# A change to a kernel

A Trainium2 kernel in Tile. Each change is traced through the code before it is run; then its result is given, and at the end why.

## The inputs

From the reference program:

~~~python
D_MODEL = 2048
BATCH = 1
SEQ = 256
DEPTH = 1
N_MIXERS = 2
GRID_W = 64
N_HEADS = 16
HEAD_DIM = D_MODEL // N_HEADS
WIN_H_MAX = 8
WIN_W = 16
CONV_WIDTH = 31
D_FF = 4 * D_MODEL
N_CONV_LAYERS = (DEPTH + N_MIXERS - 1) // N_MIXERS
N_NA_LAYERS = DEPTH // N_MIXERS
NORM_EPS = 1e-5
CHUNK = 64
HEAD_DIM_2 = 128
N_HEADS_SB = 8
N_HEADS_FOX = 8
W_SB = N_HEADS_SB * HEAD_DIM_2
W_FOX = N_HEADS_FOX * HEAD_DIM_2
MIX_WIDTH = W_SB + W_FOX
IN_COLS = 3 * W_SB + 3 * W_FOX + N_HEADS_FOX
D_FF_2 = 4 * D_MODEL
Q_BLOCK = 128
EPS = 1e-6
_drawn_inputs = setup_inputs
def setup_inputs(seed=0):
    out = dict(first_inputs(seed))
    for name, value in second_inputs(seed + 1).items():
        if name != "x":
            out[name + "_2"] = value
    return out
def setup_inputs(seed=0):
    import zlib
    import numpy as np
    out = dict(_drawn_inputs(seed))
    spreads = {}
    factors = {'norm_mix_g': 3.879,
     'norm_ffn_g': 2.925,
     'conv_b_pw1': 3.34,
     'conv_ln_g': 3.372,
     'conv_ln_b': 3.562,
     'conv_b_dw': 5.631,
     'conv_b_pw2': 5.415}
    for name, (base, spread) in spreads.items():
        noise = np.random.default_rng([zlib.crc32(name.encode()), seed]).standard_normal(out[name].shape)
        drawn = base * np.exp(spread * noise) if base else spread * noise
        out[name] = __import__('jax').numpy.asarray(drawn.astype(out[name].dtype))
    for name, factor in factors.items():
        out[name] = (out[name] * factor).astype(out[name].dtype)
    return out
~~~

## The kernel

This version passes the check below. Parts that the changes do not touch are left out, as marked.

~~~python
from contextlib import ExitStack
import concourse.bass as bass
import concourse.tile as tile
from concourse import mybir
from concourse._compat import with_exitstack
from concourse.masks import make_identity
F32 = mybir.dt.float32
F32R = mybir.dt.float32r
AF = mybir.ActivationFunctionType
ALU = mybir.AluOpType
AX = mybir.AxisListType
PSUM = bass.MemoryType.PSUM
P = 128
T = 256
D = 2048
FF = 8192
KT = 31
PAD = 15
NB = 16
HD = 128
# ... lines 21 to 27 stand in the diff
@with_exitstack
def kernel_body(
    ctx, tc, x, norm_mix_g, norm_ffn_g, final_norm_g, w_pw1, b_pw1, w_dw, b_dw,
    ln_g, ln_b, w_pw2, b_pw2, ffn_up, ffn_down, g_attn, w_in, b_f, g_out_sb,
    g_out_fox, w_out, g_mlp, w_up2, w_down2, g_final, out,
):
    nc = tc.nc
    x, out = x[0], out[0]
    norm_mix_g, norm_ffn_g, g_attn, g_mlp = (a[0] for a in (norm_mix_g, norm_ffn_g, g_attn, g_mlp))
    w_pw1, b_pw1, w_dw, b_dw, ln_g, ln_b, w_pw2, b_pw2 = (
        a[0] for a in (w_pw1, b_pw1, w_dw, b_dw, ln_g, ln_b, w_pw2, b_pw2))
    ffn_up, ffn_down, w_in, w_out, w_up2, w_down2 = (
        a[0] for a in (ffn_up, ffn_down, w_in, w_out, w_up2, w_down2))
    g_out_sb, g_out_fox = g_out_sb[0], g_out_fox[0]
    const = ctx.enter_context(tc.tile_pool(name="const", bufs=1))
    wpool = ctx.enter_context(tc.tile_pool(name="wpool", bufs=3))
    xpool = ctx.enter_context(tc.tile_pool(name="xpool", bufs=7))
    work = ctx.enter_context(tc.tile_pool(name="work", bufs=6))
    small = ctx.enter_context(tc.tile_pool(name="small", bufs=2))
    psum = ctx.enter_context(tc.tile_pool(name="psum", bufs=2, space=PSUM))
    def ps2(shape, name):
        return psum.tile(shape, F32, tag="ps2", name=name, bufs=2)
    def ps1(shape, name):
        return psum.tile(shape, F32, tag="ps1", name=name, bufs=4)
    def wk(shape, name):
        return work.tile(shape, F32, tag="wk", name=name)
    def xt_tile(name):
        return xpool.tile([P, 4, 2, T], F32R, tag="xt", name=name)
    state = {}
    ident = const.tile([P, P], F32, name="ident")
    ones = const.tile([P, P], F32, name="ones")
    ones_c = const.tile([P, P], F32, name="ones_c")
# ... lines 60 to 62 left out
    col = const.tile([P, 4], F32, name="col")
    vt = const.tile([P, 176], F32, name="vt")
    wd = const.tile([P, NB, 32], F32, name="wd")
    bf16c = const.tile([16, 1], F32, name="bf16c")
    gcomb = const.tile([P, NB], F32, name="gcomb")
    res = const.tile([P, 2, D], F32, name="res")
    one_c, eps1_c, eps2_c, zero_c = (col[:, i:i + 1] for i in range(4))
    G_MIX, G_FFN, G_ATTN, G_MLP, G_FIN, B_DW, LN_G, LN_B = (16 * i for i in range(8))
    B_PW1, G_SB, G_FOX = 128, 160, 168
    def vcol(base, i):
        return vt[:, base + i:base + i + 1]
    def bcast_rows(v, name):
        t = xpool.tile([P, D], F32, tag="xt", name=name)
        nc.scalar.dma_start(out=t, in_=bass.AP(tensor=v.tensor, offset=v.offset, ap=[[0, P], [1, D]]))
        return t
# ... lines 78 to 81 left out
    def load(i):
        srcs, lo = steps[i][0]
        raw = wpool.tile([P, D], F32, tag="raw", name=f"raw{i}")
# ... lines 85 to 89 left out
    def split(i):
        srcs, eng = steps[i][0]
        raw = raws.pop(i)
# ... lines 93 to 100 left out
    def defer(n, fn):
        pending.append([n, fn])
# ... lines 103 to 132 left out
    mm = nc.tensor.matmul
# ... lines 134 to 136 left out
    def transpose_chunk(src, h, c, gain, dst):
        pt = ps1([P, 4, P], f"pt{h}{c}")
        for k in range(4):
            nc.tensor.transpose(pt[:, k, :], src[:, k * P:(k + 1) * P], ident)
        xf = wk([P, 4, P], "xf")
        g = gain[:, 4 * c:4 * c + 4].unsqueeze(2).to_broadcast([P, 4, P])
        nc.vector.tensor_tensor(out=xf, in0=pt, in1=g, op=ALU.mult)
        split_act(xf, dst[:, :, 0, h * P:(h + 1) * P], dst[:, :, 1, h * P:(h + 1) * P])
    def newton(r, a, t):
        nc.vector.tensor_tensor(out=t, in0=r, in1=r, op=ALU.mult)
        nc.vector.tensor_tensor(out=t, in0=t, in1=a, op=ALU.mult)
        nc.vector.tensor_scalar(out=t, in0=t, scalar1=-0.5, scalar2=1.5, op0=ALU.mult, op1=ALU.add)
        nc.vector.tensor_tensor(out=r, in0=r, in1=t, op=ALU.mult)
    def rstd_of(ss, eps, name):
        a = small.tile([P, 2], F32, tag="rs_a", name="rs_a")
        t = small.tile([P, 2], F32, tag="rs_t", name="rs_t")
        r = small.tile([P, 2], F32, tag=name, name=name)
        nc.vector.tensor_reduce(out=a, in_=ss, axis=AX.X, op=ALU.add)
        nc.vector.tensor_scalar(out=a, in0=a, scalar1=1.0 / D, scalar2=eps, op0=ALU.mult, op1=ALU.add)
        nc.scalar.activation(out=t, in_=a, func=AF.Ln)
        nc.scalar.activation(out=r, in_=t, func=AF.Exp, scale=-0.5)
        newton(r, a, t)
        return r
    def sumsq(ss, h, c):
        junk = wk([P, 512], "junk")
        nc.scalar.activation(out=junk, in_=res[:, h, c * 512:(c + 1) * 512], func=AF.Square,
                             accum_out=ss[:, h, c:c + 1])
    def new_ss(name):
        return small.tile([P, 2, 4], F32, tag="ss", name=name, bufs=2)
    def ws_unit(ps, hi, lo, xt, kq, m0=0, nm=4):
        for m in range(nm):
            for k in range(4):
                wh, wl = hi[:, k, m * P:(m + 1) * P], lo[:, k, m * P:(m + 1) * P]
                o = ps[m]
                last = kq == 3 and k == 3
                if last:
                    mm(o[:, 0:T], wl, xt[:, k, 0, :], start=False, stop=False, skip_group_check=True)
                mm(o, wh, xt[:, k, :, :], start=(kq == 0 and k == 0), stop=last)
                if not last:
                    mm(o[:, 0:T], wl, xt[:, k, 0, :], start=False, stop=False, skip_group_check=True)
    def xs_unit(ps, hi, lo, xt, first, last):
        for h in range(2):
            tok = slice(h * P, (h + 1) * P)
            for k in range(4):
                xh, xl = xt[:, k, 0, tok], xt[:, k, 1, tok]
                mm(ps[h], xh, hi[:, k, :], start=(first and k == 0), stop=False)
                mm(ps[h], xh, lo[:, k, :], start=False, stop=False)
# ... lines 184 to 241 stand in the diff
        for b in (0, 2):
            nc.gpsimd.affine_select(out=fmask[:, b, :], in_=fmask[:, b, :], pattern=[[-1, P]],
                                    compare_op=ALU.is_ge, fill=NEG, base=0, channel_multiplier=1)
            nc.gpsimd.affine_select(out=smask[:, b, :], in_=smask[:, b, :], pattern=[[1, P]],
# ... lines 246 to 253 stand in the diff
    s_bc = p1.tile([P, T], F32, name="s_bc")
    delta = p1.tile([P, T], F32, name="delta")
    lnr = p1.tile([P, T], F32, name="lnr")
# ... lines 257 to 277 stand in the diff
    def stats(xs, last=False):
        sq = wk([P, T], "sq")
        nc.scalar.activation(out=sq, in_=xs, func=AF.Square)
        if not last:
            nc.gpsimd.tensor_tensor(out=acc1, in0=acc1, in1=xs, op=ALU.add)
            nc.gpsimd.tensor_tensor(out=acc2, in0=acc2, in1=sq, op=ALU.add)
# ... lines 284 to 338 stand in the diff
                                  (acc2, state.pop(("sq", 14)), state.pop(("sq", 15))))):
            for j, rr in enumerate(rows):
                mm(e[:, i, :], ones_c, rr, start=(j == 0), stop=(j == 2))
        nc.scalar.copy(delta, e[:, 0, :])
        a, t = wk([P, T], "ln_a"), wk([P, T], "ln_t")
        nc.vector.tensor_tensor(out=t, in0=delta, in1=delta, op=ALU.mult)
        nc.vector.scalar_tensor_tensor(out=a, in0=e[:, 1, :], scalar=EPS1, in1=t, op0=ALU.add, op1=ALU.subtract)
        nc.scalar.activation(out=t, in_=a, func=AF.Ln)
        nc.scalar.activation(out=lnr, in_=t, func=AF.Exp, scale=-0.5)
        newton(lnr, a, t)
        ys = [xt_tile(f"y{q}") for q in range(4)]
        for cb in range(NB):
            t = wk([P, T], "ln_x")
            nc.vector.tensor_tensor(out=t, in0=xs_t[:, cb, :], in1=delta, op=ALU.subtract)
            nc.vector.tensor_tensor(out=t, in0=t, in1=lnr, op=ALU.mult)
            y = wk([P, T], "ln_y")
            nc.scalar.activation(out=y, in_=t, func=AF.Silu, bias=vcol(LN_B, cb), scale=vcol(LN_G, cb))
            split_act(y, ys[cb // 4][:, cb % 4, 0, :], ys[cb // 4][:, cb % 4, 1, :])
        state["y"] = ys
    def stage1_group(gi):
        cbs = groups[gi]
        if len(cbs) == 2:
            for kq in range(4):
                c0 = cbs[0] * P
# ... lines 363 to 371 stand in the diff
                            wh, wl = hi[:, k, m * P:(m + 1) * P], lo[:, k, m * P:(m + 1) * P]
                            first = kq == 0 and k == 0
                            last = kq == 3 and k == 3
                            mm(ps[:, m, :], wh, xt[:, k, 0, :], start=first and m % 2 == 0, stop=False,
                               skip_group_check=True)
                            mm(ps[:, m, :], wh, xt[:, k, 1, :], start=False, stop=False, skip_group_check=True)
                            mm(ps[:, m, :], wl, xt[:, k, 0, :], start=False, stop=last, skip_group_check=True)
                    if kq == 3:
                        glu(gi, ps)
                        defer(2, lambda: conv(gi))
                step(unit, fn)
        else:
            for kq in range(2):
                c0 = cbs[0] * P
                unit = ([(8, 256, 0, w_pw1[kq * 1024:(kq + 1) * 1024, c0:c0 + P]),
                         (8, 256, P, w_pw1[kq * 1024:(kq + 1) * 1024, D + c0:D + c0 + P])], "p")
                def fn(hi, lo, kq=kq):
                    if kq == 0:
                        state["pw1"] = ps2([P, 4, T], f"pw1_{gi}")
                        state["dg", gi] = diags(gi)
                    ps = state["pw1"]
                    for m in range(2):
                        for k in range(8):
                            xt = state["xa"][(kq * 8 + k) // 4]
                            wh, wl = hi[:, k, m * P:(m + 1) * P], lo[:, k, m * P:(m + 1) * P]
                            o = ps[:, 2 * m, :]
                            mm(o, wh, xt[:, k % 4, 0, :], start=(kq == 0 and k == 0), stop=False)
                            mm(o, wh, xt[:, k % 4, 1, :], start=False, stop=False)
                            mm(o, wl, xt[:, k % 4, 0, :], start=False, stop=(kq == 1 and k == 7))
                    if kq == 1:
                        glu(gi, ps)
                        if gi == 7:
                            defer(1, lambda: conv(gi))
# ... lines 405 to 408 left out
    def post_chunk(c, ss, gain, xts, delay):
        for h in range(2):
            sumsq(ss, h, c)
        def tr():
            xt = xt_tile("xn")
# ... lines 414 to 419 left out
    def pw2():
        def evac(ps, c):
# ... lines 422 to 428 left out
            if c == 3:
                r = rstd_of(state["ss"], EPS1, "r1")
                r2 = small.tile([P, 2], F32, tag="rsq", name="rsq1")
# ... lines 432 to 435 left out
        for q, c in order:
            def fn(hi, lo, q=q, c=c):
# ... lines 438 to 443 left out
                ps = state["pp", c]
# ... lines 445 to 448 left out
    def ffn(w_u, w_d, tail):
        NG = FF // 512
        def up(g):
            for kq in range(4):
                def fn(hi, lo, kq=kq):
# ... lines 454 to 457 left out
                    if kq == 3:
                        act = xt_tile("act")
                        for i in range(2):
                            ps = pss[i]
# ... lines 462 to 469 left out
        def down(g):
            for c in range(4):
                def fn(hi, lo, c=c):
                    ps = [ps1([P, 512], f"dn{h}") for h in range(2)]
                    xs_unit(ps, hi, lo, state["act", g], True, True)
                    for h in range(2):
                        r = res[:, h, c * 512:(c + 1) * 512]
                        nc.vector.scalar_tensor_tensor(out=r, in0=ps[h], scalar=state["rsq"][:, h:h + 1], in1=r,
                                                       op0=ALU.mult, op1=ALU.add)
                    if g == NG - 1:
                        tail(c)
                    if c == 3:
                        state.pop(("act", g))
                step(unit_std(w_d, g * 512, c * 512), fn)
        up(0)
        for g in range(NG):
            if g + 1 < NG:
                up(g + 1)
            down(g)
    def ffn1_tail(c):
        if c == 0:
            state["ss"] = new_ss("ss2")
            state["xt"] = []
            nc.vector.tensor_tensor(out=gcomb, in0=vt[:, G_FIN:G_FIN + 16], in1=vt[:, G_ATTN:G_ATTN + 16], op=ALU.mult)
            state["row"] = bcast_rows(final_norm_g, "gfin1")
        post_chunk(c, state["ss"], gcomb, state["xt"], 1)
        if c == 3:
            state["r1"] = rstd_of(state["ss"], EPS1, "r1")
            state["after"] = second_norm
    def second_norm():
        r1, rowbc = state["r1"], state.pop("row")
        ss = new_ss("ss3")
        for c in range(4):
            for h in range(2):
                r = res[:, h, c * 512:(c + 1) * 512]
# ... lines 505 to 523 stand in the diff
        state["ap"] = ap
        wf = ap.tile([P, NB, 8], F32, name="wf")
        nc.scalar.dma_start(out=wf, in_=w_in[:, 6144:6152].rearrange("(k p) c -> p k c", p=P))
        state["wf"] = wf
    def forget_gate():
        ap, wf = state["ap"], state["wf"]
        pf = ps1([P, T], "pf")
        for kb in range(NB):
            rep = ap.tile([P, 16, 8], F32, tag="wfr", name="wfr", bufs=2)
            nc.vector.tensor_copy(rep, wf[:, kb, :].unsqueeze(1).to_broadcast([P, 16, 8]))
            wh = ap.tile([P, P], F32R, tag="wfh", name="wfh", bufs=2)
            wl = ap.tile([P, P], F32R, tag="wfl", name="wfl", bufs=2)
            split_act(rep.rearrange("p a b -> p (a b)"), wh, wl)
            xt = state["xt"][kb // 4]
            k = kb % 4
            mm(pf, wh, xt[:, k, 0, :], start=(kb == 0), stop=False)
            mm(pf, wh, xt[:, k, 1, :], start=False, stop=False)
            mm(pf, wl, xt[:, k, 0, :], start=False, stop=(kb == NB - 1))
        f = wk([16, T], "f_a")
        a = wk([16, T], "f_b")
        c16 = ap.tile([16, T], F32, name="c16")
        nc.vector.tensor_tensor(out=f, in0=pf[0:16, :], in1=state["rb"][0:16, 0, :], op=ALU.mult)
        nc.vector.tensor_scalar(out=f, in0=f, scalar1=bf16c, scalar2=None, op0=ALU.add)
        nc.scalar.activation(out=a, in_=f, func=AF.Abs)
        nc.scalar.activation(out=a, in_=a, func=AF.Exp, scale=-1.0)
        nc.scalar.activation(out=a, in_=a, func=AF.Ln, bias=one_c[0:16, :])
        nc.vector.scalar_tensor_tensor(out=f, in0=f, scalar=0.0, in1=a, op0=ALU.min, op1=ALU.subtract)
        nc.vector.memset(a, 1.0)
        nc.vector.tensor_tensor_scan(out=c16, data0=a, data1=f, initial=0.0, op0=ALU.mult, op1=ALU.add)
        state["c16"] = c16
# ... lines 554 to 560 stand in the diff
            def z_step(heads=heads, st=st):
                for h in heads:
                    z = ps1([P, 3, P], f"z{h}")
                    if kind == "fox":
                        hh = 4 * grp + h
                        lr = [wk([16, T], t) for t in ("lf", "rf")]
                        nc.vector.tensor_scalar(out=lr[0], in0=state["c16"], scalar1=ident[0:16, hh:hh + 1],
                                                scalar2=ident[0:16, 8 + hh:9 + hh], op0=ALU.mult, op1=ALU.subtract)
                        nc.vector.tensor_scalar(out=lr[1], in0=state["c16"], scalar1=ident[0:16, 8 + hh:9 + hh],
                                                scalar2=ident[0:16, hh:hh + 1], op0=ALU.mult, op1=ALU.add)
                        mm(z[:, 0, :], qT[:, h, 0:P], kT[:, h, 0:P], start=True, stop=False)
                        mm(z[:, 0, :], lr[0][:, 0:P], lr[1][:, 0:P], start=False, stop=True)
                        o = z[:, 1:3, :]
                        mm(o, qT[:, h, P:T], kT[:, h, :], start=True, stop=False)
                        mm(o, lr[0][:, P:T], lr[1], start=False, stop=True)
                        zm = ap.tile([P, 3, P], F32, tag="at", name="zm", bufs=6)
                        nc.vector.tensor_tensor(out=zm, in0=z, in1=fmask, op=ALU.add)
                        mx = small.tile([P, 2], F32, tag="mx", name="mx")
                        nc.vector.tensor_reduce(out=mx[:, 0:1], in_=zm[:, 0, :], axis=AX.X, op=ALU.max)
                        nc.vector.tensor_reduce(out=mx[:, 1:2], in_=zm[:, 1:3, :], axis=AX.XY, op=ALU.max)
                        nc.vector.tensor_scalar(out=mx, in0=mx, scalar1=-1.0, scalar2=None, op0=ALU.mult)
                        sm = small.tile([P, 2], F32, tag="sm", name="sm")
                        pe = ap.tile([P, 3, P], F32, tag="at", name="pe", bufs=6)
                        nc.scalar.activation(out=pe[:, 0, :], in_=zm[:, 0, :], func=AF.Exp, bias=mx[:, 0:1],
                                             accum_out=sm[:, 0:1])
                        nc.scalar.activation(out=pe[:, 1:3, :], in_=zm[:, 1:3, :], func=AF.Exp, bias=mx[:, 1:2],
                                             accum_out=sm[:, 1:2])
                        nc.vector.reciprocal(out=sm, in_=sm)
                        nc.vector.tensor_scalar(out=pe[:, 0, :], in0=pe[:, 0, :], scalar1=sm[:, 0:1], scalar2=None,
                                                op0=ALU.mult)
                        nc.vector.tensor_scalar(out=pe[:, 1:3, :], in0=pe[:, 1:3, :], scalar1=sm[:, 1:2], scalar2=None,
                                                op0=ALU.mult)
                        st["p", h] = pe
                    else:
                        mm(z[:, 0:2, :], kT[:, h, 0:P], qT[:, h, :], start=True, stop=True, skip_group_check=True)
                        mm(z[:, 2, :], kT[:, h, P:T], qT[:, h, P:T], start=False, stop=True, skip_group_check=True)
                        e = ap.tile([P, 3, P], F32, tag="at", name="e", bufs=6)
# ... lines 598 to 604 left out
            def mid_step(heads=heads, st=st):
                for h in heads:
# ... lines 607 to 611 left out
                        a = ap.tile([P, 3, P], F32, tag="at", name="pTs", bufs=6)
                        nc.scalar.copy(a, pt)
                    else:
                        z, e = st["z", h], st["e", h]
                        mm(z[:, 0:2, :], tri, e[:, 0:2, :], start=False, stop=True, skip_group_check=True)
                        mm(z[:, 2, :], tri, e[:, 2, :], start=False, stop=True, skip_group_check=True)
                        mm(z[:, 1, :], state["negones"], e[:, 2, :], start=False, stop=True, skip_group_check=True)
                        a = ap.tile([P, 3, P], F32, tag="at", name="a", bufs=6)
                        nc.scalar.activation(out=a, in_=z, func=AF.Exp)
                        nc.vector.tensor_tensor(out=a, in0=a, in1=smask, op=ALU.mult)
                    st["a", h] = a
            def av_step(heads=heads, st=st):
                o = ps1([P, 2, T], "o")
                for i, h in enumerate(heads):
# ... lines 626 to 630 left out
                    mm(o[:, i, :], v[:, 0, h * HD:(h + 1) * HD], b01, start=(i == 0), stop=True, skip_group_check=True)
                    mm(o[:, i, P:T], v[:, 1, h * HD:(h + 1) * HD], b2, start=False, stop=True, skip_group_check=True)
                sq = wk([P, 2, T], "osq")
                nc.scalar.activation(out=sq, in_=o, func=AF.Square)
                st["o"], st["sq"] = o, sq
            def norm_step(heads=heads, st=st):
                o, sq = st["o"], st["sq"]
                m = ps1([P, 2, T], "om")
                mm(m, state["ones_h"], sq, start=True, stop=True)
                l, r, t = wk([P, 2, T], "hl"), wk([P, 2, T], "hr"), wk([P, 2, T], "ht")
                nc.scalar.activation(out=l, in_=m, func=AF.Ln, bias=eps2_c)
                nc.scalar.activation(out=r, in_=l, func=AF.Exp, scale=-0.5)
                nc.vector.tensor_tensor(out=t, in0=r, in1=r, op=ALU.mult)
                nc.vector.scalar_tensor_tensor(out=t, in0=m, scalar=EPS2, in1=t, op0=ALU.add, op1=ALU.mult)
                nc.vector.tensor_scalar(out=t, in0=t, scalar1=-0.5, scalar2=1.5, op0=ALU.mult, op1=ALU.add)
                nc.vector.tensor_tensor(out=r, in0=r, in1=t, op=ALU.mult)
                for i, h in enumerate(heads):
                    g = vcol(G_FOX if kind == "fox" else G_SB, 4 * grp + h)
# ... lines 649 to 656 stand in the diff
            base = 0 if kind == "sb" else 3072
            for which in (0, 1):
                for kq in range(4):
                    def fn(hi, lo, kq=kq, which=which):
                        ap = state["ap"]
                        if kq == 0:
                            state["pj"] = [ps2([P, 2, 512], f"pj{i}") for i in range(2)]
                        pss = state["pj"]
                        ws_unit([pss[m // 2][:, m % 2, :] for m in range(4)], hi, lo, state["xt"][kq], kq)
                        if kq == 3:
                            dst = ap.tile([P, 4, T], F32, tag="qk", name=f"qk{which}", bufs=4)
                            rb = state["rb"][:, 1 - which:2 - which, :].to_broadcast([P, 2, T])
                            for i in range(2):
                                t = wk([P, 2, T], "q_t")
                                nc.scalar.copy(t, pss[i][:, :, T:2 * T])
                                nc.vector.tensor_tensor(out=t, in0=pss[i][:, :, 0:T], in1=t, op=ALU.add)
                                nc.vector.tensor_tensor(out=dst[:, 2 * i:2 * i + 2, :], in0=t, in1=rb, op=ALU.mult)
                            state["qk", gi, which] = dst
                            if gi == 0 and which == 0:
                                defer(1, forget_gate)
                    step(unit_std(w_in, kq * 512, base + 1024 * which + 512 * grp), fn)
            for kq in range(4):
                def fn(hi, lo, kq=kq):
                    ap = state["ap"]
                    if kq == 0:
                        state["pjv"] = [ps1([P, 512], f"pv{h}") for h in range(2)]
                    xs_unit(state["pjv"], hi, lo, state["xt"][kq], kq == 0, kq == 3)
                    if kq == 3:
                        v = ap.tile([P, 2, 512], F32, tag="v", name="v", bufs=2)
                        for h in range(2):
                            nc.scalar.activation(out=v[:, h, :], in_=state["pjv"][h], func=AF.Copy,
                                                 scale=state["rt"][:, h:h + 1])
                        mt = xt_tile("mt")
                        state["mt", gi] = mt
                        sts = attention(kind, grp, (state["qk", gi, 0], state["qk", gi, 1]), v, mt)
                        for n, s in zip((1, 2, 3, 4, 5, 6, 7, 8), sts):
                            defer(n, s)
                step(unit_std(w_in, kq * 512, base + 2048 + 512 * grp), fn)
        for gi, (kind, grp) in enumerate(GROUPS):
            proj(kind, grp, gi)
        rows = {0: 1024, 1: 1536, 2: 0, 3: 512}
        for c in range(4):
            for gi in range(3):
                def fn(hi, lo, gi=gi, c=c):
                    if gi == 0:
                        state["wo"] = [ps1([P, 512], f"wo{h}") for h in range(2)]
                    xs_unit(state["wo"], hi, lo, state["mt", gi], gi == 0, gi == 2)
                    if gi == 2:
                        for h in range(2):
                            r = res[:, h, c * 512:(c + 1) * 512]
                            nc.vector.tensor_tensor(out=r, in0=state["wo"][h], in1=r, op=ALU.add)
                step(unit_std(w_out, rows[gi], c * 512), fn)
        for c in range(4):
            def fn(hi, lo, c=c):
                ps = [ps1([P, 512], f"wo{h}") for h in range(2)]
                xs_unit(ps, hi, lo, state["mt", 3], True, True)
                for h in range(2):
                    r = res[:, h, c * 512:(c + 1) * 512]
                    nc.vector.tensor_tensor(out=r, in0=ps[h], in1=r, op=ALU.add)
                if c == 0:
                    state["ss"] = new_ss("ss4")
                    state["xt"] = []
                post_chunk(c, state["ss"], vt[:, G_MLP:G_MLP + 16], state["xt"], 1)
                if c == 3:
                    r = rstd_of(state["ss"], EPS2, "r1")
                    r2 = small.tile([P, 2], F32, tag="rsq", name="rsq2")
                    nc.vector.tensor_tensor(out=r2, in0=r, in1=r, op=ALU.mult)
                    state["rsq"] = r2
            step(unit_std(w_out, rows[3], c * 512), fn)
    def ffn2_tail(c):
        if c == 0:
            state["ss"] = new_ss("ss5")
            state["row"] = bcast_rows(g_final, "gfin2")
        rowbc = state["row"]
        for h in range(2):
            sumsq(state["ss"], h, c)
        for h in range(2):
            r = res[:, h, c * 512:(c + 1) * 512]
            nc.vector.tensor_tensor(out=r, in0=r, in1=rowbc[:, c * 512:(c + 1) * 512], op=ALU.mult)
        if c == 3:
            r = rstd_of(state["ss"], EPS2, "r1")
            for cc in range(2):
                for h in range(2):
                    v = res[:, h, cc * 1024:(cc + 1) * 1024]
                    if h == 0:
                        nc.scalar.activation(out=v, in_=v, func=AF.Copy, scale=r[:, h:h + 1])
                    else:
                        nc.vector.tensor_scalar(out=v, in0=v, scalar1=r[:, h:h + 1], scalar2=None, op0=ALU.mult)
                    eng = nc.sync if h == 0 else nc.scalar
                    eng.dma_start(out=out[h * P:(h + 1) * P, cc * 1024:(cc + 1) * 1024], in_=v)
    for gi in range(len(groups)):
# ... lines 748 to 750 left out
    mixer()
    ffn(w_up2, w_down2, ffn2_tail)
    first_ffn = steps[48][1]
    def opened(hi, lo):
        open_attention()
        ones_h = state["ap"].tile([P, P], F32, name="ones_h")
        nc.gpsimd.memset(ones_h, 1.0 / HD)
        negones = state["ap"].tile([P, P], F32, name="negones")
        nc.gpsimd.memset(negones, -1.0)
        state["ones_h"], state["negones"] = ones_h, negones
# ... lines 761 to 772 stand in the diff
        "conv_b_dw", "conv_ln_g", "conv_ln_b", "conv_w_pw2", "conv_b_pw2", "ffn_w_up", "ffn_w_down",
        "g_attn_2", "w_in_2", "b_f_2", "g_out_sb_2", "g_out_fox_2", "w_out_2", "g_mlp_2", "w_up_2",
        "w_down_2", "g_final_2"]
_OUTS = [((1, 256, 2048), "float32")]
def kernel(**inputs):
    import numpy as _np
    import concourse.bacc as _bacc
    import concourse.tile as _tile
    from concourse import mybir as _mybir
    from concourse.bass_utils import run_bass_kernel_spmd as _run
    nc = _bacc.Bacc("TRN2", target_bir_lowering=False, num_devices=1)
    arrays, args = {}, []
    for name in _INS:
        a = _np.ascontiguousarray(inputs[name])
        arrays[f"in_{name}_dram"] = a
        args.append(nc.dram_tensor(f"in_{name}_dram", a.shape, _mybir.dt.from_np(a.dtype), kind="ExternalInput").ap())
    for i, (shape, dtype) in enumerate(_OUTS):
        dt = _mybir.dt.from_np(_np.dtype(dtype))
        args.append(nc.dram_tensor(f"out_{i}_dram", shape, dt, kind="ExternalOutput").ap())
# ... lines 792 to 796 left out
~~~

## The check

Each version is built for the chip and then run in the instruction-level simulator with its race detector on. The run must end, and the outputs must be finite and agree with the reference within bounds. A version can fail by a data race, a semaphore race, a deadlock, NaN or inf, wrong values, a read of memory that it has not written, or a refusal by the build. The simulator fills memory that was never written with NaN and refuses most reads of bytes that still belong to an earlier tile. Tile gives a tile its slot at its first write; tiles of one tag take their slots in the order in which the code first writes them, while other ready work may be reordered; a deadlock over slots is found when the kernel is built. The race detector takes semaphore waits and drains, with what follows from them, as order. Queue order serves between TensorE's matmuls and transposes, except in the row-tile case below; on another engine it does not order a compute instruction's write after an earlier compute instruction's read, whatever the distance. It also counts as data races, when nothing orders them, two engines on one PSUM bank and 32-partition quadrant, reads included; two matmuls from different row tiles of one tiling mode into one bank and quadrant; and two Pool instructions in which different Q7 cores both read or both write the same 16 partitions, the cores being counted from each operand's start partition. A wait on an engine's compute instruction covers its earlier compute instructions. Most reads of SBUF or PSUM bytes last written under another tensor's name are refused, padding included.

## Change 1, to the kernel above

~~~diff
--- before.py
+++ after.py
@@ -21,7 +21,7 @@
 EPS1 = 1e-5
 EPS2 = 1e-6
 NEG = -3.0e38
-N_PE = 4
+N_PE = 3
 N_PE_LAST = (10, 15)
 LOADS = 3
 SPLITS = 2
@@ -184,58 +184,65 @@
                 mm(ps[h], xl, hi[:, k, :], start=False, stop=(last and k == 3))
     s1 = ExitStack()
     p1 = s1.enter_context(tc.tile_pool(name="stage1", bufs=1))
+    cpool = s1.enter_context(tc.tile_pool(name="cpool", bufs=4))
     def prologue():
+        nc.vector.memset(col[:, 0:1], 1.0)
+        nc.vector.memset(col[:, 1:2], EPS1)
+        nc.vector.memset(col[:, 2:3], EPS2)
+        nc.vector.memset(col[:, 3:4], 0.0)
+        warm = small.tile([P, 2], F32, tag="rs_t", name="warm")
+        nc.scalar.activation(out=warm[:, 0:1], in_=one_c, func=AF.Ln)
+        nc.scalar.activation(out=warm[:, 1:2], in_=zero_c, func=AF.Exp)
         for h in range(2):
             for j in range(2):
                 nc.sync.dma_start(out=res[:, h, j * 1024:(j + 1) * 1024],
                                   in_=x[h * P:(h + 1) * P, j * 1024:(j + 1) * 1024])
         make_identity(nc, ident)
-        nc.vector.memset(col[:, 0:1], 1.0)
-        nc.vector.memset(col[:, 1:2], EPS1)
-        nc.vector.memset(col[:, 2:3], EPS2)
-        nc.vector.memset(col[:, 3:4], 0.0)
-        nc.vector.memset(ones, 1.0)
         va = wk([P, P], "va")
         vb = wk([P, P], "vb")
         for i, g in enumerate((norm_mix_g, norm_ffn_g, g_attn, g_mlp, final_norm_g, b_dw, ln_g, ln_b)):
-            nc.scalar.dma_start(out=va[16 * i:16 * i + 16, :], in_=g.rearrange("(k p) -> k p", p=P))
-        nc.scalar.dma_start(out=vb[0:32, :], in_=b_pw1.rearrange("(k p) -> k p", p=P))
-        nc.scalar.dma_start(out=vb[32:40, :], in_=g_out_sb.rearrange("(k p) -> k p", p=P))
-        nc.scalar.dma_start(out=vb[40:48, :], in_=g_out_fox.rearrange("(k p) -> k p", p=P))
-        wdr = wpool.tile([P, D], F32, tag="raw", name="wdr")[0:KT, :]
-        nc.scalar.dma_start(out=wdr, in_=w_dw)
-        rowbc = bcast_rows(b_pw2, "bpw2")
-        for j in range(2):
-            nc.scalar.dma_start(out=bf16c[8 * j:8 * j + 8, :], in_=b_f.rearrange("o p -> p o"))
+            nc.gpsimd.dma_start(out=va[16 * i:16 * i + 16, :], in_=g.rearrange("(k p) -> k p", p=P))
+        nc.gpsimd.dma_start(out=vb[0:32, :], in_=b_pw1.rearrange("(k p) -> k p", p=P))
+        nc.gpsimd.dma_start(out=vb[32:40, :], in_=g_out_sb.rearrange("(k p) -> k p", p=P))
+        nc.gpsimd.dma_start(out=vb[40:48, :], in_=g_out_fox.rearrange("(k p) -> k p", p=P))
         ss0 = new_ss("ss0")
+        nc.vector.memset(ss0, 0.0)
         for h in range(2):
-            for c in range(4):
-                sumsq(ss0, h, c)
+            for j in range(2):
+                for c in range(2):
+                    sumsq(ss0, h, 2 * j + c)
         r = rstd_of(ss0, EPS1, "r0")
         pv = ps1([P, 512], "pv")
         nc.tensor.transpose(pv[:, 0:P], va, ident)
         nc.tensor.transpose(pv[:, P:176], vb[:48, :], ident[:48, :48])
-        nc.scalar.copy(vt, pv[:, :176])
-        xts = []
-        for c in range(4):
-            xt = xt_tile(f"xa{c}")
-            xts.append(xt)
-            for h in range(2):
-                xn = wk([P, 512], "xn")
-                src = res[:, h, c * 512:(c + 1) * 512]
-                if h == 0:
-                    nc.scalar.activation(out=xn, in_=src, func=AF.Copy, scale=r[:, h:h + 1])
-                else:
-                    nc.vector.tensor_scalar(out=xn, in0=src, scalar1=r[:, h:h + 1], scalar2=None, op0=ALU.mult)
-                transpose_chunk(xn, h, c, vt[:, G_MIX:G_MIX + 16], xt)
-        state["xa"] = xts
-        pw = ps1([P, NB, 32], "pw")
-        for cb in range(NB):
-            nc.tensor.transpose(pw[:, cb, 0:KT], wdr[:, cb * P:(cb + 1) * P], ident[:KT, :KT])
-        nc.vector.tensor_copy(wd[:, :, 0:KT], pw[:, :, 0:KT])
+        nc.vector.tensor_copy(vt, pv[:, :176])
+        state["r0"], state["xa"] = r, []
+        nc.vector.memset(ones, 1.0)
+    def first_chunk(c):
+        r = state["r0"]
+        xt = xt_tile(f"xa{c}")
         for h in range(2):
-            nc.gpsimd.tensor_tensor(out=res[:, h, :], in0=res[:, h, :], in1=rowbc, op=ALU.add)
-        nc.gpsimd.memset(ones_c, 1.0 / 1024)
+            xn = wk([P, 512], "xn")
+            src = res[:, h, c * 512:(c + 1) * 512]
+            if h == 0:
+                nc.scalar.activation(out=xn, in_=src, func=AF.Copy, scale=r[:, h:h + 1])
+            else:
+                nc.vector.tensor_scalar(out=xn, in0=src, scalar1=r[:, h:h + 1], scalar2=None, op0=ALU.mult)
+            transpose_chunk(xn, h, c, vt[:, G_MIX:G_MIX + 16], xt)
+        state["xa"].append(xt)
+    def load_conv_weights():
+        for q in range(4):
+            wdr = wk([KT, 512], "wdr")
+            nc.scalar.dma_start(out=wdr, in_=w_dw[:, q * 512:(q + 1) * 512])
+            pw = ps1([P, 4, 32], "pw")
+            for k in range(4):
+                nc.tensor.transpose(pw[:, k, 0:KT], wdr[:, k * P:(k + 1) * P], ident[:KT, :KT])
+            nc.vector.tensor_copy(wd[:, 4 * q:4 * q + 4, 0:KT], pw[:, :, 0:KT])
+    def late_constants():
+        rowbc = bcast_rows(b_pw2, "bpw2")
+        for j in range(2):
+            nc.scalar.dma_start(out=bf16c[8 * j:8 * j + 8, :], in_=b_f.rearrange("o p -> p o"))
+        nc.gpsimd.memset(ones_c, 1.0 / 768)
         nc.gpsimd.memset(fmask, 0.0)
         nc.gpsimd.memset(smask, 1.0)
         nc.gpsimd.memset(tri, -1.0)
@@ -246,8 +253,13 @@
                                     compare_op=ALU.is_ge, fill=0.0, base=-1, channel_multiplier=-1)
         nc.gpsimd.affine_select(out=tri, in_=tri, pattern=[[-1, P]], compare_op=ALU.is_ge,
                                 fill=0.0, base=0, channel_multiplier=1)
+        state["bpw2"] = rowbc
+    def add_bias_rows():
+        rowbc = state.pop("bpw2")
+        for h in range(2):
+            nc.gpsimd.tensor_tensor(out=res[:, h, :], in0=res[:, h, :], in1=rowbc, op=ALU.add)
     xs_t = p1.tile([P, NB, T], F32, name="xs_t")
-    u_t = [p1.tile([P, 2, T + 2 * PAD], F32, name=f"u{i}") for i in range(3)]
+    u_t = [p1.tile([P, 2, T + 2 * PAD], F32, name=f"u{i}") for i in range(2)]
     acc0 = p1.tile([P, T], F32, name="acc0")
     acc1 = p1.tile([P, T], F32, name="acc1")
     acc2 = p1.tile([P, T], F32, name="acc2")
@@ -257,21 +269,27 @@
     groups = [(2 * i, 2 * i + 1) for i in range(7)] + [(14,), (15,)]
     def glu(gi, ps):
         cbs = groups[gi]
-        u = u_t[gi % 3]
+        u = u_t[gi % 2]
+        state["u_p", gi] = []
         for i, cb in enumerate(cbs):
             sg = wk([P, T], "sg")
             nc.scalar.activation(out=sg, in_=ps[:, 2 + i, :], func=AF.Sigmoid, bias=vcol(B_PW1, 16 + cb))
-            nc.vector.scalar_tensor_tensor(out=u[:, i, PAD:PAD + T], in0=ps[:, i, :], scalar=vcol(B_PW1, cb),
+            up = ps1([P, 512], "u_p")
+            nc.vector.memset(up[:, 0:PAD], 0.0)
+            nc.vector.memset(up[:, T + PAD:T + 2 * PAD], 0.0)
+            nc.vector.scalar_tensor_tensor(out=up[:, PAD:PAD + T], in0=ps[:, i, :], scalar=vcol(B_PW1, cb),
                                            in1=sg, op0=ALU.add, op1=ALU.mult)
+            nc.scalar.copy(u[:, i, PAD:PAD + T], up[:, PAD:PAD + T])
+            state["u_p", gi].append(up)
     def diags(gi):
         cbs = groups[gi]
         n = N_PE if len(cbs) == 2 else N_PE_LAST[gi - 7]
         dg = []
         for i, cb in enumerate(cbs):
             for j in range(n):
-                if len(dg) % 8 == 0:
-                    t = p1.tile([P, 8, P], F32, tag="dg", name=f"dg{gi}", bufs=3)
-                d = t[:, len(dg) % 8, :]
+                if len(dg) % 4 == 0:
+                    t = p1.tile([P, 4, P], F32, tag="dg", name=f"dg{gi}", bufs=6)
+                d = t[:, len(dg) % 4, :]
                 nc.scalar.activation(out=d, in_=ident, func=AF.Copy, scale=wd[:, cb, j:j + 1])
                 dg.append(d)
         return dg
@@ -284,55 +302,57 @@
         return sq
     def conv(gi):
         cbs = groups[gi]
-        u = u_t[gi % 3]
+        u = u_t[gi % 2]
         dg = state.pop(("dg", gi))
         ca = ps1([P, 2, T], f"ca{gi}")
-        if len(cbs) == 2:
-            n = N_PE
-            for i in range(2):
-                for j in range(n):
-                    mm(ca[:, i, :], dg[i * n + j], u[:, i, j:j + T], start=(j == 0), stop=(j == n - 1))
-            for j in range(n, KT):
-                for i, cb in enumerate(cbs):
-                    nc.vector.scalar_tensor_tensor(out=ca[:, i, :], in0=u[:, i, j:j + T],
-                                                   scalar=wd[:, cb, j:j + 1], in1=ca[:, i, :],
+        n = len(dg) // len(cbs)
+        for i in range(len(cbs)):
+            for j in range(n):
+                mm(ca[:, i, :], dg[i * n + j], u[:, i, j:j + T], start=(j == 0), stop=(j == n - 1))
+        u_p = state.pop(("u_p", gi))
+        ways = 1 if len(cbs) == 2 else 2
+        acc = {}
+        for j in range(n, KT):
+            for i, cb in enumerate(cbs):
+                src, w, k = u_p[i][:, j:j + T], wd[:, cb, j:j + 1], (i, (j - n) % ways)
+                if k in acc:
+                    nc.vector.scalar_tensor_tensor(out=acc[k], in0=src, scalar=w, in1=acc[k],
                                                    op0=ALU.mult, op1=ALU.add)
-            for i, cb in enumerate(cbs):
-                v = xs_t[:, cb, :]
-                if cb < 8:
-                    nc.scalar.activation(out=v, in_=ca[:, i, :], func=AF.Identity, bias=vcol(B_DW, cb))
-                    nc.gpsimd.tensor_tensor(out=acc0, in0=acc0, in1=v, op=ALU.add)
+                    continue
+                acc[k] = cpool.tile([P, T], F32, tag="acc", name="acc")
+                if cb < 8 or k[1] == 1:
+                    nc.vector.tensor_scalar(out=acc[k], in0=src, scalar1=w, scalar2=None, op0=ALU.mult)
                 else:
-                    nc.vector.scalar_tensor_tensor(out=v, in0=ca[:, i, :], scalar=vcol(B_DW, cb), in1=s_bc,
-                                                   op0=ALU.add, op1=ALU.subtract)
-                    stats(v)
-            if gi == 3:
-                sp = ps1([P, T], "sp")
-                mm(sp, ones_c, acc0, start=True, stop=True)
-                nc.scalar.copy(s_bc, sp)
-                nc.gpsimd.memset(ones_c, 1.0 / D)
-                for cb in range(8):
-                    nc.gpsimd.tensor_tensor(out=xs_t[:, cb, :], in0=xs_t[:, cb, :], in1=s_bc, op=ALU.subtract)
-                    stats(xs_t[:, cb, :])
+                    nc.vector.scalar_tensor_tensor(out=acc[k], in0=src, scalar=w, in1=s_bc,
+                                                   op0=ALU.mult, op1=ALU.subtract)
+        for i, cb in enumerate(cbs):
+            if ways == 2:
+                nc.vector.tensor_tensor(out=acc[i, 0], in0=acc[i, 0], in1=acc[i, 1], op=ALU.add)
+            nc.vector.scalar_tensor_tensor(out=xs_t[:, cb, :], in0=ca[:, i, :], scalar=vcol(B_DW, cb),
+                                           in1=acc[i, 0], op0=ALU.add, op1=ALU.add)
+        if gi < 6:
+            defer(4, lambda: conv_out(gi))
+        elif gi == 6:
+            defer(1, lambda: conv_out(gi))
         else:
-            cb = cbs[0]
-            n = N_PE_LAST[gi - 7]
-            for j in range(n):
-                mm(ca[:, 0, :], dg[j], u[:, 0, j:j + T], start=(j == 0), stop=(j == n - 1))
-            a = [wk([P, T], f"cv{i}") for i in range(2)]
-            for j in range(n, KT):
-                i = (j - n) % 2
-                w = wd[:, cb, j:j + 1]
-                src = u[:, 0, j:j + T]
-                if j == n:
-                    nc.vector.tensor_scalar(out=a[0], in0=src, scalar1=w, scalar2=vcol(B_DW, cb),
-                                            op0=ALU.mult, op1=ALU.add)
-                else:
-                    nc.vector.scalar_tensor_tensor(out=a[i], in0=src, scalar=w, in1=s_bc if j == n + 1 else a[i],
-                                                   op0=ALU.mult, op1=ALU.subtract if j == n + 1 else ALU.add)
-            nc.vector.tensor_tensor(out=a[0], in0=a[0], in1=a[1], op=ALU.add)
-            nc.vector.tensor_tensor(out=xs_t[:, cb, :], in0=ca[:, 0, :], in1=a[0], op=ALU.add)
-            state["sq", cb] = stats(xs_t[:, cb, :], last=True)
+            state["sq", cbs[0]] = stats(xs_t[:, cbs[0], :], last=True)
+    def conv_out(gi):
+        cbs = groups[gi]
+        if gi <= 2:
+            for cb in cbs:
+                nc.gpsimd.tensor_tensor(out=acc0, in0=acc0, in1=xs_t[:, cb, :], op=ALU.add)
+        if gi == 2:
+            sp = ps1([P, T], "sp")
+            mm(sp, ones_c, acc0, start=True, stop=True)
+            nc.scalar.copy(s_bc, sp)
+            nc.gpsimd.memset(ones_c, 1.0 / D)
+            cbs = range(6)
+        if gi == 2 or gi == 3:
+            for cb in cbs:
+                nc.gpsimd.tensor_tensor(out=xs_t[:, cb, :], in0=xs_t[:, cb, :], in1=s_bc, op=ALU.subtract)
+        if gi >= 2:
+            for cb in cbs:
+                stats(xs_t[:, cb, :])
     def layer_norm():
         e = ps1([P, 2, T], "lne")
         for i, rows in enumerate(((acc1, xs_t[:, 14, :], xs_t[:, 15, :]),
@@ -363,9 +383,18 @@
                 unit = ([(4, 512, 0, w_pw1[kq * 512:(kq + 1) * 512, c0:c0 + 256]),
                          (4, 512, 256, w_pw1[kq * 512:(kq + 1) * 512, D + c0:D + c0 + 256])], "p")
                 def fn(hi, lo, kq=kq):
+                    if gi == 0:
+                        first_chunk(kq)
                     if kq == 0:
                         state["pw1"] = ps2([P, 4, T], f"pw1_{gi}")
+                    if gi == 0 and kq == 3:
+                        load_conv_weights()
+                    if kq == (3 if gi == 0 else 0):
                         state["dg", gi] = diags(gi)
+                    if gi == 1 and kq == 0:
+                        late_constants()
+                    if gi == 2 and kq == 0:
+                        add_bias_rows()
                     ps, xt = state["pw1"], state["xa"][kq]
                     for m in range(4):
                         for k in range(4):
@@ -505,19 +534,23 @@
                 nc.vector.scalar_tensor_tensor(out=r, in0=r, scalar=r1[:, h:h + 1], in1=rowbc[:, c * 512:(c + 1) * 512],
                                                op0=ALU.mult, op1=ALU.mult)
                 sumsq(ss, h, c)
-        r2 = rstd_of(ss, EPS2, "r2")
-        rt = small.tile([P, 2], F32, tag="rt", name="rt")
-        nc.vector.tensor_tensor(out=rt, in0=r1, in1=r2, op=ALU.mult)
-        state["rt"] = rt
-        pr = ps1([P, T], "pr")
-        for h in range(2):
-            dgr = wk([P, P], "dgr")
-            nc.vector.tensor_scalar(out=dgr, in0=ident, scalar1=rt[:, h:h + 1], scalar2=None, op0=ALU.mult)
-            mm(pr[:, h * P:(h + 1) * P], ones, dgr, start=True, stop=True)
-        rb = state["ap"].tile([P, 2, T], F32, name="rb")
-        nc.scalar.copy(rb[:, 0, :], pr)
-        nc.scalar.activation(out=rb[:, 1, :], in_=pr, func=AF.Copy, scale=float(HD) ** -0.5)
-        state["rb"] = rb
+        def rate():
+            r2 = rstd_of(ss, EPS2, "r2")
+            rt = small.tile([P, 2], F32, tag="rt", name="rt")
+            nc.vector.tensor_tensor(out=rt, in0=r1, in1=r2, op=ALU.mult)
+            state["rt"] = rt
+            def spread():
+                pr = ps1([P, T], "pr")
+                for h in range(2):
+                    dgr = wk([P, P], "dgr")
+                    nc.vector.tensor_scalar(out=dgr, in0=ident, scalar1=rt[:, h:h + 1], scalar2=None, op0=ALU.mult)
+                    mm(pr[:, h * P:(h + 1) * P], ones, dgr, start=True, stop=True)
+                rb = state["ap"].tile([P, 2, T], F32, name="rb")
+                nc.scalar.copy(rb[:, 0, :], pr)
+                nc.scalar.activation(out=rb[:, 1, :], in_=pr, func=AF.Copy, scale=float(HD) ** -0.5)
+                state["rb"] = rb
+            defer(1, spread)
+        defer(1, rate)
     s2 = ExitStack()
     def open_attention():
         ap = s2.enter_context(tc.tile_pool(name="attn", bufs=1))
@@ -554,7 +587,7 @@
     def attention(kind, grp, qk, v, mt):
         ap = state["ap"]
         qT, kT = qk
-        out_steps = []
+        per_pair = []
         for pair in range(2):
             st = {}
             heads = (2 * pair, 2 * pair + 1)
@@ -649,8 +682,8 @@
                     nc.vector.scalar_tensor_tensor(out=l[:, i, :], in0=o[:, i, :], scalar=g, in1=r[:, i, :],
                                                    op0=ALU.mult, op1=ALU.mult)
                 split_act(l, mt[:, heads[0]:heads[0] + 2, 0, :], mt[:, heads[0]:heads[0] + 2, 1, :])
-            out_steps += [z_step, mid_step, av_step, norm_step]
-        return out_steps
+            per_pair.append((z_step, mid_step, av_step, norm_step))
+        return [s for both in zip(*per_pair) for s in both]
     GROUPS = (("fox", 0), ("fox", 1), ("sb", 0), ("sb", 1))
     def mixer():
         def proj(kind, grp, gi):
@@ -761,12 +794,12 @@
         first_ffn(hi, lo)
     steps[48] = (steps[48][0], opened)
     with tc.manual_schedule():
+        prologue()
         nc.gpsimd.memset(acc0, 0.0)
         nc.gpsimd.memset(acc1, 0.0)
         nc.gpsimd.memset(acc2, 0.0)
         for u in u_t:
             nc.gpsimd.memset(u, 0.0)
-        prologue()
         emit_all()
     s2.close()
 _INS = ["x", "norm_mix_g", "norm_ffn_g", "final_norm_g", "conv_w_pw1", "conv_b_pw1", "conv_w_dw",
~~~

### Trace

1. The diff in order.
- `N_PE` goes from 4 to 3.
- The prologue is split into `prologue`, `first_chunk`, `load_conv_weights`, `late_constants` and `add_bias_rows`. The column loads move to the gpsimd queue, and `wdr` moves from tag raw to tag wk.
- `cpool` is new, with 4 slots of 1 KiB.
- `u_t` drops from 3 to 2 tiles.
- `glu` writes new ps1 tiles `u_p` and copies them into `u`.
- `dg` becomes 6 slots of 2 KiB, from 3 of 4 KiB.
- `conv` accumulates in SBUF, and `conv_out` is split off it.
- Stage 1 calls the new pieces.
- `second_norm` defers `rate` and then `spread`.
- Attention steps are interleaved by pair.
- The acc and u memsets follow the prologue.

2. Prologue. Are `one_c` and `zero_c` written before the warm activations? The four column memsets come first. `warm` takes tag rs_t (2 slots, same shape) and is never read, and `rstd_of` writes its own `t` in full. `va` gets 8 x 16 = 128 rows. `vb` gets rows 0:48, and only `vb[:48, :]` is read. Tag wk has 6 slots: `va` and `vb` hold two until their transposes, and the eight junk tiles rotate through four. `ss0` is zeroed and then written by 2 x 2 x 2 sums, with chunk index 2j+c covering 0 to 3.

3. Late constants. `vt` is complete before `first_chunk` reads it. `wd` is filled for q 0..3 at group 0, kq 3, before `diags(0)` in the same function. `pw[:, k, 0:KT]` is all that is read back, so column 31 stays untouched. `late_constants` runs at group 1, kq 0. `res` gets its bias at group 2, kq 0, after all four `first_chunk` calls read it. Tag xt then holds four `xa` tiles plus `bpw2`, 5 of 7.

4. `glu`. Legal operands? `up` is one bank and 286 of its 512 columns are used: 0:15 and 271:286 zeroed, 15:271 computed. The op has one PSUM input, `ps`, and `sg` in SBUF; the PSUM page allows fp32 VectorE writes. `conv` reads `u_p[i][:, j:j + T]`, at most 30+256 = 286, so every column is written. PE reads `u` with j at most 14, up to column 270, with the left pad from the gpsimd memset. ACT copies `up` while DVE taps read the same bank. That pair would collide if unordered, and Tile's bank tracking serialises two engines on one bank.

5. `u` with two buffers. `conv(gi)` runs one step after `glu(gi)`, right behind kq 0 of the next group. `glu(gi+2)` comes later. For the last groups, `conv(6)` falls due right after group 7's first step, before `glu(8)` reuses `u_t[0]`. Closed by `defer(2, lambda: conv(gi))`.

6. `conv` arithmetic. Pair: 6 diagonals, n = 6//2 = 3, taps 3..30 on DVE, one accumulator per block. Group 7: n = 10. Group 8: n = 15. With `ways` 2, the k[1]==0 accumulator subtracts `s_bc` and k[1]==1 does not, so it is subtracted once. The final op reads one PSUM tensor (`ca`) and SBUF `acc`. In `ca`, block 1's `start` clears the bits after block 0's group is complete, so no partial sum is lost. `acc` needs at most 2 tiles per conv out of 4.

7. The shift. `acc0` collects groups 0..2, six blocks, 768 channels; `ones_c` is 1/768, which agrees. `conv(2)` runs right after group 3 kq 0 and `conv_out(2)` four steps on, right after group 4 kq 0. `conv(4)`, the first `conv` that reads `s_bc` (cb 8), runs right after group 5 kq 0. Blocks 0..5 are shifted in `conv_out(2)`, 6 and 7 in `conv_out(3)`, and the rest in `conv`. Stats cover 0..13, and 14 and 15 enter `layer_norm` directly. `conv_out(5)` falls due right after group 7's first step and `conv_out(6)` one step after `conv(6)`. The call of `layer_norm` is left out. `ones_c` becomes 1/D after its matmul.

8. `dg` slots. Live: 2+2 for pairs, 2+3 at group 7, then 3+4 = 7 against 6 at group 8. Is that a cycle? The fourth tile of group 8 needs only `conv(7)`'s matmuls on group 7's first tile, and those need `u` and older diagonals, not group 8's. No loop closes.

9. ps1 in stage 1: two `u_p` plus `ca` plus `sp` makes 4 at group 4; with `u_p` of group 7 beside group 6's pair and its `ca`, 4 again. Fits.

10. `second_norm`. `rate` and then `spread` each come one step later. The first readers of `rb` are in the kq 3 function of the first projection. The line running `state["after"]` is left out. The reader is the fourth step of the projection and the delay is two.

11. Attention order is now z0 z1 mid0 mid1 av0 av1 norm0 norm1. Does ps1 (4 slots) suffice? For sb, `z` lives until `mid_step`, so z0 and z1 take 4. After group 2 the next eight steps use ps2, so it fits. After group 3 the next steps are `w_out`: `wo` holds 2 slots through steps 1..3, z0 takes 2 just before step 1, and z1, right after step 1's matmuls, wants 2 more. That is 6 against 4.

12. Is step 11 a forced cycle? z1 waits for `wo`, whose remaining matmuls (steps 2 and 3) need `hi`, `lo`, `mt[1]` and `mt[2]`, plus a DVE add that opens no ps1 tile. Freeing z0 instead would fail: `a` of pair 0 follows `e` of pair 1 in tag at, and those need z1. Through `wo` the loop stays open, provided the matmuls move ahead of the waiting z1 ones. Ready work may be reordered, so this is possible; strict code order on TensorE would deadlock. Likewise after step 6, o0, o1 and `wo` fill 4 and `om` waits for `wo`. What `manual_schedule` does to order is not printed.

13. Tag at: sb holds 4 `e`, then 2 `a`, which makes 6; the `e` tiles of pair 0 are free before mid1's `a`. Fox: 4 `pe` with a passing `zm`, and pair 0's `pe` leaves at its transposes. wk in `norm_step`: two `osq` plus l, r, t makes 5 of 6.

14. Space: +4096 B for `cpool`, -2288 B for one `u`, `dg` equal. The growth is small and the total cannot be formed.

15. Weighing. Values, shapes and first writes close. The one live risk is the ps1 excess after group 3, a slot deadlock at build if matmuls cannot pass a waiting one. No tag order forces it, since `wo` can finish by itself. The forecast is a pass. The riskiest new access is z1's first write, closed by the gi == 2 add `in0=state["wo"][h]`, which frees the slots.

Verdict before the run: it passes the check (chance of passing: 62 in 100).

### Result

The version deadlocked.

~~~text
DeadlockException: Deadlock detected!
Tile z2_11126 (needed by I-11127, InstMatmult from kernel.py::628) is waiting for a slot of tag 'ps1' of pool 'psum' (bufs=4); all of that tag's slots are held by wo0_11100, wo1_11101, z0_11076, z1_11085.
Tile raw230_11186 (needed by I-11187, InstDMACopy from kernel.py::88) is waiting for a slot of tag 'raw' of pool 'wpool' (bufs=3); all of that tag's slots are held by raw227_11042, raw228_11094, raw229_11144.
If the tiles on a line above must be live at the same time, raise bufs= for their tag or give some of them another tag.
  line 825, in kernel: with _tile.TileContext(nc) as tc:
~~~

## Trying a fix

Steps 11 and 12 found the fault: z2_11126 is first written while z0_11076, z1_11085, wo0_11100 and wo1_11101 fill the four ps1 slots. Releases lie behind that write in code order. The last group must finish pair 0 before opening pair 1.

~~~diff
--- before.py
+++ after.py
@@ -684,4 +684,6 @@
                 split_act(l, mt[:, heads[0]:heads[0] + 2, 0, :], mt[:, heads[0]:heads[0] + 2, 1, :])
             per_pair.append((z_step, mid_step, av_step, norm_step))
+        if (kind, grp) == GROUPS[-1]:
+            return [s for chain in per_pair for s in chain]
         return [s for both in zip(*per_pair) for s in both]
     GROUPS = (("fox", 0), ("fox", 1), ("sb", 0), ("sb", 1))
~~~

Beside two wo tiles, the last group now opens two z tiles, then o, then o with om, for each pair in turn: at most four ps1 slots. The first three groups stay interleaved, because their eight steps run beside projections that use ps2. Tag at needs no more slots than before. The remaining risk is a race or a wrong value that the failed build hid, since this version has not yet been simulated. Chance of passing: 83 in 100.

The patched version passed the check.

The run confirms that running the last group's pairs in turn removes the deadlock, and the outputs pass; nothing ran on a chip. The patch cures the fault for the check and gives up pair interleaving in one group of four. Its count of four slots holds. The try's "must finish pair 0" is too strong: the reported wait needs only pair 0's `mid_step` ahead of pair 1's `z_step`. Step 12 did not find the fault either: it named the deadlock under strict code order and then dismissed it. The `wo` accumulators are another place to mend: the printed `w_out` steps leave ps2 idle. No run isolated the forecast's claim on tag `at`.

## Why change 1 failed

The check's rule is that tiles of one tag are first written in code order. A waiting first write therefore needs some holder whose release depends neither on the waiting tile nor on work that is kept behind it. Here the rest of the `wo` matmuls follow z2's on TensorE, and pair 0's `a` follows pair 1's `e` in tag `at`. Before the change, `out_steps += [z_step, mid_step, av_step, norm_step]` gave that: pair 0's `mid_step` stood between the two `z_step` calls and released two slots, even with `wo` open.

On a chip. The build stops while the instructions are being ordered, so no program exists and nothing reaches a chip.

The trace in hindsight. Step 11 counted "6 against 4", the real cause. Step 12 dismissed it: "Through `wo` the loop stays open, provided the matmuls move ahead of the waiting z1 ones." That proviso was assumed. Step 15 wrongly took z1's first write as closed by the `gi == 2` add, which needs those same matmuls, and turned the proviso into "No tag order forces it, since `wo` can finish by itself."

The printed code says `with tc.manual_schedule():`, and all these matmuls are on TensorE. Step 12 itself stated that strict code order would deadlock, and it had rightly closed the other exit through tag `at`. What `manual_schedule` does to order is not printed, but the deadlock shows that the `wo` matmuls did not pass the waiting write. With both exits behind that write, the proviso should have weighed against a pass.

Step 12's second suspicion, o0, o1 and `wo` filling four slots while `om` waits, was not tested. The patched version does not have it: the last group closes pair 0's `o` and `om` before it opens pair 1's `z` tiles, so `wo`, one `o` and one `om` make four.

To carry over. When deferred steps are interleaved under a manual schedule, count the tag's live tiles at each step together with the accumulators opened by the steps between. Where the count exceeds `bufs`, require that some holder can be released without the waiting tile and without work queued behind its first write on the same engine, rather than hoping that later matmuls overtake it. A later reader on another engine can still free a slot if all that it needs is ready.
